# A change to a kernel

A Trainium2 kernel in raw Bass for eight cores. Each change is traced through the code before it is run; then its result is given, and at the end why.

## The inputs

From the reference program:

~~~python
D_MODEL = 2048
BATCH = 1
SEQ = 512
DEPTH = 1
N_HEADS_A = 8
HEAD_DIM_A = 128
D_A = N_HEADS_A * HEAD_DIM_A
MOBA_BLOCK = 256
MOBA_TOPK = 3
Q_CHUNK = 32
N_BUCKETS = 32
MAX_DISTANCE = 128
N_HEADS_B = 8
QK_DIM_B = 128
V_DIM_B = 128
D_B_QK = N_HEADS_B * QK_DIM_B
D_B = N_HEADS_B * V_DIM_B
RET_CHUNK = 128
ROT_BASE = 10000.0
D_PLE = 256
EPS = 1e-6
SPLIT_SIZES = (D_A, D_A, D_A, D_A, D_B_QK, D_B_QK, D_B, D_B, D_MODEL, D_MODEL)
D_IN = sum(SPLIT_SIZES)
kernel_name = 'hybrid_moba_retention_gated_block'
_drawn_inputs = setup_inputs
def setup_inputs(seed: int = 0) -> dict:
    key = jax.random.key(seed)
    ks = jax.random.split(key, 13)
    f32 = jnp.float32
    nrm = lambda k, shape, s: jax.random.normal(k, shape, f32) * s
    return {
        'x': nrm(ks[0], (BATCH, SEQ, D_MODEL), 1.0),
        'p': nrm(ks[1], (DEPTH, BATCH, SEQ, D_PLE), 1.0),
        'g_mix': 1.0 + nrm(ks[2], (DEPTH, D_MODEL), 0.02),
        'w_in': nrm(ks[3], (DEPTH, D_MODEL, D_IN), D_MODEL ** -0.5),
        'w_a': nrm(ks[4], (DEPTH, D_A, D_MODEL), D_A ** -0.5),
        'w_b': nrm(ks[5], (DEPTH, D_B, D_MODEL), D_B ** -0.5),
        'w_out': nrm(ks[6], (DEPTH, D_MODEL, D_MODEL), D_MODEL ** -0.5),
        'g_ple': 1.0 + nrm(ks[7], (DEPTH, D_MODEL), 0.02),
        'w_ple_gate': nrm(ks[8], (DEPTH, D_MODEL, D_MODEL), D_MODEL ** -0.5),
        'w_ple_proj': nrm(ks[9], (DEPTH, D_PLE, D_MODEL), D_PLE ** -0.5),
        'rel_bias': nrm(ks[10], (N_BUCKETS, N_HEADS_A), 0.5),
        'g_final': 1.0 + nrm(ks[11], (D_MODEL,), 0.02),
    }
def setup_inputs(seed=0):
    import zlib
    import numpy as np
    out = dict(_drawn_inputs(seed))
    spreads = {}
    factors = {'g_mix': 4.705, 'g_ple': 8.0, 'rel_bias': 3.112, 'g_final': 2.905}
    for name, (base, spread) in spreads.items():
        noise = np.random.default_rng([zlib.crc32(name.encode()), seed]).standard_normal(out[name].shape)
        drawn = base * np.exp(spread * noise) if base else spread * noise
        out[name] = __import__('jax').numpy.asarray(drawn.astype(out[name].dtype))
    for name, factor in factors.items():
        out[name] = (out[name] * factor).astype(out[name].dtype)
    return out
~~~

## The kernel

This version passes the check below. Parts that the changes do not touch are left out, as marked.

~~~python
from contextlib import ExitStack
import numpy as np
import concourse.bass as bass
from concourse import mybir
CORES = 8
P = 128
S, D = 512, 2048
NH, DH = 8, 128
D_A = NH * DH
D_PLE = 256
EPS = 1e-6
BUCKETS, MAX_DISTANCE = 32, 128
BLOCK = 256
ROT_BASE = 10000.0
MASK = -1.0e30
BIG = 1.0e38
KT = D // P
TT = S // P
OWN = S // CORES
PER = OWN // TT
CH = 512
STEP = 2 * CH
PAIRS = NH // 2
CHUNKS = KT // 2
REV = S + PER
WIDTH = [(TT - kt) * P for kt in range(TT)]
SEEN = [sum(WIDTH[:kt]) for kt in range(TT + 1)]
F32, F32R = mybir.dt.float32, mybir.dt.float32r
ACT = mybir.ActivationFunctionType
ALU = mybir.AluOpType
AX = mybir.AxisListType
COPY = ACT.Copy
SCALE = float(DH) ** -0.5
UNITS = [("q_b", "h", KT), ("q_a", "h", KT), ("z_b", "h", KT), ("z_a", "h", KT), ("g_b0", "h", KT), ("g_b1", "h", KT),
# ... lines 35 to 37 left out
UNIT = {name: i for i, (name, *_) in enumerate(UNITS)}
ACC = {"q_b": 4, "q_a": 5, "z_b": 4, "z_a": 5, "g_b0": 4, "g_b1": 4, "g_a0": 4, "g_a1": 4, "ple0": 4, "ple1": 4, "b0": 4,
       "b1": 5, "a0": 0, "a1": 2, "out0": 4, "out1": 5, "gate0": 0, "gate1": 3}
TURN_BANK, SCORE_BANK, FOLD_BANK, MEAN_BANK = 6, 7, 5, 2
Y_BANK = 7, 1
RING = 9
HIS = 3
CTX_RING = 4
BEHIND = 2
X_SLOTS, EXTRA_SLOTS = 16, 4
LONG = {"own_turn": 1.5, "own": 0.87, "keys": 5.6, "fold": 1.2, "scores_a": 3.85, "ctx": 2.0, "val": 0.9,
        "unit_turn": 0.65, "scores_b": 1.0, "turn_b": 0.6, "turn_a": 0.55, "x_rms": 2.0, "y_turn": 0.6}
DRAWN_OUT, DRAWN_OUT_END = 1.06, 180.0
BLOCK_LONG = 1.53
BLOCKS = "own", "keys", "fold", "val", "xT", "xn"
LEAD = 4.0
SPLIT_AHEAD = 4
BLOCK_AHEAD = 3
SOFT = (0.0, 3.0, 0.8, 2.4), (3.0, 3.0, 0.8, 2.4), (5.6, 2.4, 0.8, 2.0), (7.6, 2.0, 0.8, 2.0)
KEPT = 6
class Plan:
    def __init__(self):
        self.entries, self.due = [], []
        self.pe, self.dma, self.s = 9.0, 3.0, 0
        self.own = []
        self.hold, self.keep = False, 0
    def emit(self, kind, *rest):
        if kind in BLOCKS:
            self.entries.append((kind, self.s) + rest)
            self.s += 1
            self.dma += BLOCK_LONG
        else:
            self.entries.append((kind,) + rest)
        self.pe += LONG.get(kind, 0.0) * (DRAWN_OUT if self.pe < DRAWN_OUT_END else 1.0)
    def flush(self, everything=False):
        while self.due and (everything or self.due[0][0] <= self.pe):
            _, (entry, *later) = self.due.pop(0)
            self.emit(*entry)
            if later:
                self.chain(*later)
    def chain(self, first, *later):
        delay, *entry = first
        self.due.append((self.pe + delay, (entry,) + later))
        self.due.sort(key=lambda d: d[0])
    def job(self, delay, *entry):
        self.chain((delay,) + entry)
    def step(self, kind, *rest, behind=()):
        self.emit(kind, *rest)
        for entry in behind:
            self.emit(*entry)
        self.hold = False
        self.flush()
    def split(self, *block):
        at, passed = len(self.entries), 0
        while at and self.entries[at - 1][0] not in ("keys", "x_square", "split") and passed < SPLIT_AHEAD:
            at -= 1
            passed += self.entries[at][0] in BLOCKS
        self.entries.insert(at, ("split",) + block)
    def want(self, *names):
        for name in names:
            self.own += [(UNIT[name], k) for k in range(UNITS[UNIT[name]][2])]
    def own_step(self):
        u, k = self.own.pop(0)
        self.emit("own", u, k)
        name, _, steps = UNITS[u]
        if k == steps - 1:
            self.hold = True
            self.emit("unit_out", u)
            if name[:2] == "q_" or name[0] == "a" or name[:3] == "out":
                self.chain((1.4, "unit_turn", u), (0.0, "unit_in", u))
            if name[:4] == "gate":
                self.job(1.0, "unit_in", u)
        self.flush()
    def fill(self, most=99, least=0):
        n = 0
        while len(self.own) > self.keep and n < most and (n < least or (not self.hold and self.dma + BLOCK_LONG <= self.pe - LEAD)):
            self.own_step()
            n += 1
def make_plan():
    plan = Plan()
    step, job, fill = plan.step, plan.job, plan.fill
    plan.emit("load", "gains")
    plan.want("q_b", "q_a", "z_b", "z_a", "g_b0", "g_b1", "g_a0", "g_a1", "ple0", "ple1")
    for k in range(CHUNKS):
        plan.split("xT", k)
        plan.split("keys", 0, k)
        plan.emit("xT", k)
        step("keys", 0, k, behind=[("x_square", k)])
        if k == 0:
            for name in ("eyes", "x_tok"):
                plan.emit("load", name)
            plan.dma += 1.6
            job(0.0, "own_scale")
            plan.emit("own_turn")
            job(0.0, "own_rms")
        if k == 3:
            plan.emit("load", "bias")
            plan.emit("load", "turn")
            plan.dma += 2.0
            job(0.0, "bias_row")
        if k == 5:
            plan.emit("load", "gap")
            plan.dma += 0.8
            plan.chain(*[(4.0, "decay_made", pair) for pair in range(PAIRS)])
        if k:
            fill()
# ... lines 144 to 164 left out
    def context(n):
        step("ctx", n)
        plan.emit("ctx_out", n)
    def fold(ft):
        step("fold", ft)
        plan.emit("fold_in", ft)
    values = []
    def value():
        if values:
            step("val", values.pop(0))
    def scores(c):
        plan.emit("xn", c)
        step("scores_a", c)
        plan.emit("split", "xn", c)
# ... lines 179 to 181 left out
        fold(2 * c + 1)
        fill(least=1)
        if c:
            scores(c - 1)
    fill(least=2)
    scores(CHUNKS - 1)
    for b in range(TT):
        soft, exp, norm, turn = SOFT[b]
        plan.chain((soft, "soft", b), (exp, "exp", b), (norm, "norm", b), (turn, "turn_a", b), (0.0, "p_a", b))
    for j in range(CHUNKS + BEHIND):
        while values:
            fill(most=2)
            value()
# ... lines 195 to 198 left out
            plan.want("b0", "b1")
            plan.keep = KEPT
        if j < CHUNKS:
            values += [2 * j, 2 * j + 1]
        if j >= BEHIND:
            if j == BEHIND:
                assert ("p_a", TT - 1) in plan.entries
            values += [KT + 2 * (j - BEHIND), KT + 2 * (j - BEHIND) + 1]
        for n in values:
            context(n)
    fill()
    while values:
        value()
# ... lines 212 to 214 left out
    plan.flush(everything=True)
# ... lines 216 to 220 left out
        plan.own = [(u, k) for half in range(2) for u in pair for k in range(half * KT // 2, (half + 1) * KT // 2)]
# ... lines 222 to 226 left out
    plan.flush(everything=True)
    plan.emit("finish")
    return plan.entries
def queue_order(plan):
    order = []
    for e in plan:
        if e[0] in BLOCKS or e[0] == "load":
            at, passed = len(order), 0
            while e[0] in ("xT", "keys") and at and order[at - 1][0] == "own" and passed < BLOCK_AHEAD:
                at, passed = at - 1, passed + 1
            order.insert(at, e)
    return order
PLAN = make_plan()
QUEUE = queue_order(PLAN)
STREAM = [e for e in PLAN if e[0] in BLOCKS]
WEIGHTS = [e for e in STREAM if e[0] not in ("xT", "xn")]
W_OF = {(e[0],) + e[2:]: w for w, e in enumerate(WEIGHTS)}
S_OF = {(e[0],) + e[2:]: e[1] for e in STREAM}
CTX_OF = {e[1]: i for i, e in enumerate(e for e in PLAN if e[0] == "ctx")}
SPLIT_OF = {e[1:]: n for n, e in enumerate(e for e in PLAN if e[0] == "split")}
RING_SLOT = X_SLOTS
HI_SLOT = RING_SLOT + RING
EXTRA_SLOT = HI_SLOT + HIS
SLOTS = EXTRA_SLOT + EXTRA_SLOTS
def share_slots():
    lands, highs = {}, {}
    free = [(RING_SLOT + i, None) for i in range(RING)]
    high = [(HI_SLOT + i, None) for i in range(HIS)]
    queue = [e[1] for e in QUEUE if e[0] in BLOCKS]
    def give():
        while free and queue:
            lands[queue.pop(0)] = free.pop(0)
    splits_left = 2 * CHUNKS
    for e in PLAN:
        give()
        if e[0] == "split" and S_OF[e[1:]] not in lands:
            raise ValueError(f"{e} comes before a slot for its block")
        if e[0] == "split" and e[1] == "keys":
            highs[S_OF[e[1:]]] = high.pop(0)
            splits_left -= 1
        if e[0] in ("own", "fold", "val", "keys"):
            former = "step", W_OF[(e[0],) + e[2:]]
            free.append((lands[e[1]][0], former))
            if e[0] == "keys":
                (high if len(high) < splits_left else free).append((highs[e[1]][0], former))
        elif e[0] == "split" and e[1] in ("xT", "xn"):
            free.append((lands[S_OF[e[1:]]][0], (e[1], e[2])))
        elif e[0] == "scores_a" and e[1] == CHUNKS - 1:
            free += [(EXTRA_SLOT + i, ("scores_a", e[1])) for i in range(EXTRA_SLOTS)]
        elif e[0] == "ctx" and e[1] >= KT and e[1] % 2:
            i = (e[1] - KT) // 2
            free += [(i, ("ctx", e[1])), (CHUNKS + i, ("ctx", e[1]))]
    give()
    return lands, highs
LANDS, HIGHS = share_slots()
LANDINGS = {s: 1 + sum(LANDS[t][0] == LANDS[s][0] for t in before) for before, s in
            ((order[:i], s) for order in [[e[1] for e in QUEUE if e[0] in BLOCKS]] for i, s in enumerate(order))}
def own_positions(core):
    i, tile = np.arange(OWN) // TT, np.arange(OWN) % TT
    return P * (TT - 1 - tile) + PER * core + PER - 1 - i
def shape_constants(core):
# ... lines 288 to 303 left out
    gap = np.tile(np.where(diff >= 0, diff, BIG).astype(f), (2, 1))
    log_gamma = np.repeat(np.log(gamma).astype(f).reshape(PAIRS, 2).T, OWN, axis=0)
    eye, own = np.eye(P, dtype=f), np.eye(OWN, dtype=f)
    turn = np.stack([cos, sin], axis=1)
    eyes = np.concatenate([eye, np.tile(own, (2, 2)), log_gamma], axis=1)
# ... lines 309 to 311 left out
def hybrid_block(nc, w_stream, x_t, x_n, x_tok, p_own, gains, g_final, rel_bias, c_onehot, c_mask, c_turn, c_turn_own,
                 c_gap, c_eyes, c_halves, out):
    bias_row = nc.dram_tensor("bias_row", [NH, REV], F32)
    top = [(nc.sbuf_base + 31) // 32 * 32]
    def place(name, shape, dt=F32):
        offset = top[0]
        top[0] += (4 * int(np.prod(shape[1:])) + 31) // 32 * 32
        assert top[0] <= nc.sbuf_usable_end, (name, top[0], nc.sbuf_usable_end)
        return nc.alloc_sbuf_tensor_at(name, shape, dt, offset=offset), offset
    def overlay(base, size):
        used = [0]
        def put(name, shape, dt=F32):
            offset = base + used[0]
            used[0] += 4 * int(np.prod(shape[1:]))
            assert used[0] <= size, (name, used[0], size)
            return nc.alloc_sbuf_tensor_at(name, shape, dt, offset=offset)
        return put
    KIB = 1024
    xT_hi, x_at = place("xT_hi", [P, KT, S], F32R)
    xT_lo, _ = place("xT_lo", [P, KT, S], F32R)
    over_x = overlay(x_at, 64 * KIB)
    xn_hi, xn_lo = over_x("xn_hi", [P, KT, TT, P], F32R), over_x("xn_lo", [P, KT, TT, P], F32R)
    place("ring", [P, RING + HIS, STEP])
    qk_hi, qk_at = place("qk_hi", [P, 2, 2, CH], F32R)
    qk_lo, _ = place("qk_lo", [P, 2, 2, CH], F32R)
    x_sq = overlay(qk_at, 16 * KIB)("x_sq", [P, 3, STEP])
    over_slots, over_raw = overlay(x_at, 4 * STEP * SLOTS), overlay(x_at, 4 * STEP * SLOTS)
    slots = [over_slots(f"slot{i}", [P, STEP], F32R) for i in range(SLOTS)]
    raw = [over_raw(f"raw{i}", [P, STEP]) for i in range(SLOTS)]
    k_rot, k_at = place("k_rot", [P, 4, S])
    k_swap, _ = place("k_swap", [P, 4, S])
    turn_sb, _ = place("turn_sb", [P, 2, S])
    cos_sb, sin_sb = turn_sb[:, 0, :], turn_sb[:, 1, :]
    over_k = overlay(k_at, 20 * KIB)
    pA_hi, pA_lo = over_k("pA_hi", [P, SEEN[TT]], F32R), over_k("pA_lo", [P, SEEN[TT]], F32R)
    pB_hi, pB_at = place("pB_hi", [P, SEEN[TT]], F32R)
    pB_lo, _ = place("pB_lo", [P, SEEN[TT]], F32R)
    over_bias = overlay(pB_at, 10 * KIB)
    onehot, mask_row = over_bias("onehot", [BUCKETS, REV]), over_bias("mask_row", [NH, REV])
    bias_vec, rel_sb = over_bias("bias_vec", [NH, REV]), over_bias("rel_sb", [BUCKETS, NH])
    decay, decay_at = place("decay", [P, PAIRS, S])
    probs_a = overlay(decay_at, 8 * KIB)("probs_a", [P, SEEN[TT]])
    table, _ = place("table", [P, S])
    ctx_sb, _ = place("ctx_sb", [P, CTX_RING, CH])
    h, _ = place("h", [P, KT, OWN])
    x_row, _ = place("x_row", [P, 2, CH])
    t_ga, _ = place("t_ga", [P, 2, CH])
    t_gb, _ = place("t_gb", [P, 2, CH])
    ple, _ = place("ple", [P, 2, CH])
    z_a, _ = place("z_a", [P, CH])
    z_b, _ = place("z_b", [P, CH])
    q_a, _ = place("q_a", [P, NH, OWN])
    q_b, _ = place("q_b", [P, NH, OWN])
    y_a, y_a_at = place("y_a", [P, NH, OWN])
    q_swap = overlay(y_a_at, 2 * KIB)("q_swap", [P, NH, OWN])
    y_b, _ = place("y_b", [P, NH, OWN])
    nat, _ = place("nat", [P, 2, CH])
    probs, probs_at = place("probs", [P, S])
    y_row = overlay(probs_at, 2 * KIB)("y_row", [P, CH])
    gap = overlay(probs_at, 2 * KIB)("gap", [P, S])
    inv_x, _ = place("inv_x", [P, S])
    over_tail = overlay(k_at, 20 * KIB)
    m_f, x1_f = over_tail("m_f", [P, KT, OWN]), over_tail("x1_f", [P, KT, OWN])
    x1, x2 = over_tail("x1", [P, 2, CH]), over_tail("x2", [P, 2, CH])
    x2_g = over_tail("x2_g", [P, 2, CH])
    over_tail_b = overlay(pB_at, 10 * KIB)
    result, gate_t = over_tail_b("result", [P, 2, CH]), over_tail_b("gate_t", [P, 2, CH])
    over_decay = overlay(decay_at, 8 * KIB)
    junk, g_sb = over_decay("junk", [P, 2, CH]), over_decay("g_sb", [2, 2, CH])
    x_junk = overlay(decay_at, 8 * KIB)("x_junk", [P, 2, CH])
    p_sb, _ = place("p_sb", [P, 2, OWN])
    eyes, _ = place("eyes", [P, 2 * P + PAIRS])
    ident, join, log_gamma = eyes[:, 0:P], eyes[:, P:2 * P], eyes[:, 2 * P:]
    halves_sb, _ = place("halves_sb", [2, P])
    ones, _ = place("ones", [P, P])
    g_cols, _ = place("g_cols", [P, 2, KT])
    gmix_col, gple_col = g_cols[:, 0, :], g_cols[:, 1, :]
    turn_own, _ = place("turn_own", [P, 2, OWN])
    cos_own, sin_own = turn_own[:, 0, :], turn_own[:, 1, :]
    eps_col, _ = place("eps_col", [P, 1])
    own_ss, _ = place("own_ss", [P, 1])
    inv_own, _ = place("inv_own", [P, 1])
    inv_half, _ = place("inv_half", [P, 1])
    inv_quarter, _ = place("inv_quarter", [P, 1])
    inv_scale, _ = place("inv_scale", [P, 1])
    gate_sum, _ = place("gate_sum", [P, 1])
    finite, _ = place("finite", [P, 1])
    cap, _ = place("cap", [P, 1])
    neg_max, _ = place("neg_max", [P, TT])
    row_sum, _ = place("row_sum", [P, TT])
    row_inv, _ = place("row_inv", [P, TT])
    y_ss, _ = place("y_ss", [P, PAIRS])
    y_inv, _ = place("y_inv", [P, PAIRS])
    x1_ss, _ = place("x1_ss", [P, 2])
    x2_ss, _ = place("x2_ss", [P, 2])
    inv1, _ = place("inv1", [P, 1])
    inv1_half, _ = place("inv1_half", [P, 1])
    inv2, _ = place("inv2", [P, 1])
    root_warm, _ = place("root_warm", [P, 1])
    with ExitStack() as ctx:
        bank = [ctx.enter_context(nc.psum_tensor(f"bank{i}", [P, CH], F32)) for i in range(8)]
# ... lines 413 to 416 left out
        def sem(name):
            return ctx.enter_context(nc.semaphore(name))
# ... lines 419 to 425 left out
        xT_first, hi_ready, lo_ready, step_done = sem("xT_first"), sem("hi_ready"), sem("lo_ready"), sem("step_done")
# ... lines 427 to 432 left out
        nat_ready, unit_turned = sem("nat_ready"), sem("unit_turned")
# ... lines 434 to 436 left out
        k_swapped, k_cos, k_sin, k_rotated = sem("k_swapped"), sem("k_cos"), sem("k_sin"), sem("k_rotated")
        scores_b_done, probs_b_ready, p_b_turned = sem("scores_b_done"), sem("probs_b_ready"), sem("p_b_turned")
# ... lines 439 to 452 left out
        gate_tanh, gate_added, x2_ready, x2_squared, x2_scaled = (sem("gate_tanh"), sem("gate_added"), sem("x2_ready"),
                                                                  sem("x2_squared"), sem("x2_scaled"))
        x2_summed, x2_root, inv2_ready, result_ready = sem("x2_summed"), sem("x2_root"), sem("inv2_ready"), sem("result_ready")
        out_stored = sem("out_stored")
        block = ctx.enter_context(nc.Block())
        def blocks(tile):
            return tile.rearrange("p (b t) -> p b t", t=OWN)
        def tiles(row):
            return row.rearrange("p (j c) -> p j c", c=P)
        def per_token(row):
            return row.unsqueeze(1).broadcast_to([P, NH, OWN])
        def raw_of(s):
            return raw[LANDS[s][0]][:, :]
        def landing(s):
            return raw_landed[LANDS[s][0]], 16 * LANDINGS[s]
        def raw_wait(eng, s):
            semaphore, value = landing(s)
            eng.wait_ge(semaphore, value)
        def acc_of(unit):
            return bank[ACC[UNITS[unit][0]]]
# ... lines 473 to 476 left out
        def unit_done(eng, unit):
            eng.wait_ge(step_done, W_OF["own", unit, UNITS[unit][2] - 1] + 1)
        def context_bank(n):
            return bank[((3, FOLD_BANK), (0, 2))[n // KT][n % 2]]
        turn_units = [e[1] for e in PLAN if e[0] == "unit_turn"]
        def parts_of(kind, *rest):
            if kind == "xT":
                k = rest[0]
                return [t[:, 2 * k:2 * k + 2, :].rearrange("p k n -> p (k n)") for t in (xT_hi, xT_lo)]
            if kind == "xn":
                k = rest[0]
                return [t[:, 2 * k:2 * k + 2, :, :].rearrange("p k t n -> p (k t n)") for t in (xn_hi, xn_lo)]
            s = S_OF[(kind,) + rest]
            return slots[HIGHS[s][0]][:, :], slots[LANDS[s][0]][:, :]
        def pB_part(weights, kt, pair):
            n = TT - kt
            part = weights[:, SEEN[kt]:SEEN[kt] + n * P].rearrange("p (b h t) -> p h b t", b=n, h=NH)
            return part[:, 2 * pair:2 * pair + 2, :, :]
        def turned_pair(kt):
            n = TT - kt
            part = score_bank[:, kt * P:(kt + 1) * P].rearrange("p (h t b) -> p h b t", h=2, b=TT)
            return part[:, :, 0:n, :]
        def folded(ft):
            return fold_banks[ft % 2][:, :].rearrange("p (n b) -> p b n", b=TT)
        def pA_part(weights, kt, b):
            return weights[:, SEEN[kt] + b * P:SEEN[kt] + (b + 1) * P]
        @block.sync
        def _(sp):
            def slot_empty(former):
                if former is None:
                    return
                kind, i = former
                if kind == "step":
                    sp.wait_ge(step_done, i + 1)
                elif kind == "scores_a":
                    sp.wait_ge(scores_a_done, i + 1)
                elif kind == "ctx":
                    sp.wait_ge(ctx_done, CTX_OF[i] + 1)
                else:
                    sp.wait_ge(lo_ready, SPLIT_OF[kind, i] + 1)
                    if kind == "xT":
                        sp.wait_ge(x_squared, i + 1)
            for e in QUEUE:
                kind = e[0]
                if kind in BLOCKS:
                    s = e[1]
                    slot_empty(LANDS[s][1])
                    if kind == "xT":
                        src = x_t[e[2]]
                    elif kind == "xn":
                        src = x_n[e[2]]
                    else:
                        src = w_stream[W_OF[(kind,) + e[2:]]]
                    semaphore, _ = landing(s)
                    sp.dma_start(raw_of(s), src).then_inc(semaphore, 16)
                elif kind == "load":
                    what = e[1]
                    if what == "gains":
                        sp.dma_start(g_cols[:, :, :], gains).then_inc(gains_landed, 16)
                    elif what == "eyes":
                        sp.dma_start(eyes[:, :], c_eyes).then_inc(eyes_landed, 16)
                        sp.dma_start(halves_sb[:, :], c_halves).then_inc(eyes_landed, 16)
                    elif what == "x_tok":
                        sp.dma_start(x_row[:, :, :], x_tok).then_inc(row_landed, 16)
                    elif what == "bias":
                        sp.dma_start(rel_sb[:, :], rel_bias).then_inc(bias_in_landed, 16)
                        sp.dma_start(onehot[:, :], c_onehot).then_inc(bias_in_landed, 16)
                        sp.dma_start(mask_row[:, :], c_mask).then_inc(bias_in_landed, 16)
                        sp.dma_start(p_sb[:, :, :], p_own).then_inc(p_landed, 16)
                    elif what == "turn":
                        sp.dma_start(turn_sb[:, :, :], c_turn).then_inc(turn_landed, 16)
                        sp.dma_start(turn_own[:, :, :], c_turn_own).then_inc(turn_landed, 16)
                    elif what == "gap":
                        sp.dma_start(gap[:, :], c_gap).then_inc(gap_landed, 16)
                    elif what == "bias_table":
                        sp.wait_ge(bias_stored, 16)
                        for head in range(NH):
                            sp.dma_start(table[head * PER:(head + 1) * PER, :],
                                         bass.AP(bias_row, head * REV, [[1, PER], [1, S]])).then_inc(table_landed, 16)
                    elif what == "g_rows":
                        sp.wait_ge(p_a_turned, TT)
                        sp.dma_start(g_sb[:, :, :].rearrange("p u c -> p (u c)"), g_final).then_inc(rows_landed, 16)
            for u in range(2):
                sp.wait_ge(result_ready, u + 1)
                sp.dma_start(out[:, u, :], result[:, u, :]).then_inc(out_stored, 16)
            sp.wait_ge(out_stored, 32)
        @block.gpsimd
        def _(pool):
            pool.wait_ge(inv_x_ready, 1)
            for pair in range(PAIRS):
                pool.wait_ge(decay_made, pair + 1)
                for i in range(2):
                    if i:
                        pool.wait_ge(decay_scaled, 2 * pair + 1)
                    pool.tensor_tensor(decay[:, pair, :], decay[:, pair, :], inv_x[:, :], ALU.mult
                                       ).then_inc(decay_scaled, 1)
        @block.tensor
        def _(pe):
            def passes(acc, st_hi, st_lo, mv_hi, mv_lo, first, last):
                pe.matmul(acc, st_hi, mv_hi, start=first, stop=False)
                pe.matmul(acc, st_hi, mv_lo, start=False, stop=False)
                return pe.matmul(acc, st_lo, mv_hi, start=False, stop=last)
            def split_ready(*what):
                pe.wait_ge(hi_ready, SPLIT_OF[what] + 1)
                pe.wait_ge(lo_ready, SPLIT_OF[what] + 1)
            def halves(acc, st, left, right, first, last):
                pe.matmul(acc[0:OWN, :], st, left, start=first, stop=last)
                return pe.matmul(acc[OWN:P, :], st, right, start=first, stop=last)
            def key_bank_empty(n):
                pe.wait_ge(k_cos, n + 1)
                pe.wait_ge(k_swapped, 2 * (n + 1))
            def own_step(s, u, k):
                name, operand, steps = UNITS[u]
                if k == 0:
                    former = [other for other, *_ in UNITS[:u] if ACC[other] == ACC[name]]
                    if former:
                        pe.wait_ge(*emptied[former[-1]])
                    elif name == "q_a":
                        pe.wait_ge(bias_added, 2)
                    if name in ("b1", "a0", "a1", "gate1"):
                        pe.wait_ge(ctx_ready, 2 * KT)
                    if operand == "h":
                        pe.wait_ge(h_ready, 2)
                    elif operand == "p":
                        pe.wait_ge(p_landed, 16)
                    elif operand in ("y_a", "y_b"):
                        pe.wait_ge(y_ready, 1 if operand == "y_b" else 2)
                if operand == "m" and k in (0, KT // 2):
                    pe.wait_ge(m_ready, 1 if k == 0 else 2)
                if operand == "x1" and k in (0, KT // 2):
                    pe.wait_ge(x1_f_ready, 1 if k == 0 else 2)
                raw_wait(pe, s)
                st = {"h": h, "p": p_sb, "y_a": y_a, "y_b": y_b, "m": m_f, "x1": x1_f}[operand]
                halves(acc_of(u), st[:, k, :], raw_of(s)[:, 0:CH], raw_of(s)[:, CH:], k == 0, k == steps - 1
                       ).then_inc(step_done, 1)
# ... lines 612 to 640 left out
            def scores_a_step(c):
                pe.wait_ge(qk_lo_ready, 2 * (c + 1))
                if c == 0:
                    key_bank_empty(7)
                for f in range(2):
                    ft = 2 * c + f
                    hi, lo = tiles(qk_hi[:, c % 2, f, :]), tiles(qk_lo[:, c % 2, f, :])
                    for b in range(TT):
                        w = WIDTH[b]
                        mm = passes(moba[b], hi[:, b, :], lo[:, b, :], xT_hi[:, ft, 0:w], xT_lo[:, ft, 0:w],
                                    ft == 0 and b < 3, ft == KT - 1 and b != 1)
                mm.then_inc(scores_a_done, 1)
            def ctx_bank(n):
                return context_bank(n)
# ... lines 655 to 690 left out
            def turn_row(row, to=turn_bank):
                for j in range(4):
                    mm = pe.transpose(to[:, j * P:(j + 1) * P], row[:, j * P:(j + 1) * P], ident)
                return mm
# ... lines 695 to 819 left out
        def _(act):
            act.wait_ge(consts_set, 2)
            act.activation(root_warm[:, :], eps_col[:, :], ACT.Square)
            for e in PLAN:
# ... lines 824 to 869 left out
                elif kind == "unit_out":
# ... lines 871 to 873 left out
                    if name in ("q_b", "q_a"):
                        unit_done(act, u)
                        act.wait_ge(inv_cols_ready, 3)
                        act.activation(nat[:, u, :], acc, COPY, scale=inv_scale[:, 0:1]).then_inc(nat_ready, 1)
                    elif name in ("z_a", "z_b"):
                        unit_done(act, u)
# ... lines 880 to 882 left out
                    elif name[:2] == "g_":
                        unit_done(act, u)
                        tanh = t_ga if name[2] == "a" else t_gb
                        act.activation(tanh[:, int(name[3]), :], acc, ACT.Tanh, scale=inv_half[:, 0:1]).then_inc(g_ready, 1)
                    elif name[:3] == "ple":
                        unit_done(act, u)
                        act.activation(ple[:, int(name[3]), :], acc, COPY, scale=0.5).then_inc(ple_ready, 1)
                    elif name[:3] == "out":
                        i = int(name[3])
                        act.wait_ge(x1_ready, i + 1)
                        act.wait_ge(y_squared, 1)
                        act.activation(junk[:, i, :], x1[:, i, :], ACT.Square, accum_out=x1_ss[:, i:i + 1]).then_inc(x1_squared, 1)
                    elif name[:4] == "gate":
                        i = int(name[4])
                        unit_done(act, u)
                        act.wait_ge(inv1_half_ready, 1)
                        act.activation(gate_t[:, i, :], acc, ACT.Tanh, scale=inv1_half[:, 0:1]).then_inc(gate_tanh, 1)
                        if i:
                            act.activation(root_warm[:, :], eps_col[:, :], ACT.Sqrt)
                elif kind == "unit_in":
                    u = e[1]
                    name = UNITS[u][0]
                    if name in ("q_b", "q_a"):
                        act.wait_ge(unit_turned, turn_units.index(u) + 1)
                        if name == "q_a":
                            act.activation(q_a[:, :, :], blocks(turn_bank[:, :]), COPY).then_inc(q_a_ready, 1)
                        else:
                            act.wait_ge(q_cos, 1)
# ... lines 911 to 913 left out
                    elif name in ("a0", "a1"):
                        i = int(name[1])
                        act.wait_ge(unit_turned, turn_units.index(u) + 1)
                        act.activation(m_f[:, i * NH:(i + 1) * NH, :], blocks(turn_bank[:, :]), COPY).then_inc(m_ready, 1)
                    elif name[:4] == "gate":
                        i = int(name[4])
                        act.wait_ge(x2_ready, i + 1)
                        act.wait_ge(x1_squared, 2)
                        act.activation(junk[:, i, :], x2[:, i, :], ACT.Square, accum_out=x2_ss[:, i:i + 1]).then_inc(x2_squared, 1)
                elif kind == "k_turn":
                    half, j = e[1:]
                    n = 4 * half + j
                    if half:
                        act.wait_ge(k_rotated, j + 1)
                    act.wait_ge(k_cos, n + 1)
                    for to, at in ((0, 64), (64, 0)):
# ... lines 930 to 991 left out
        def _(dve):
            dve.memset(eps_col[:, :], EPS).then_inc(consts_set, 1)
            dve.memset(ones[:, :], 1.0).then_inc(consts_set, 1)
            for e in PLAN:
# ... lines 996 to 1049 left out
                elif kind == "unit_out":
# ... lines 1051 to 1064 left out
                    elif name in ("a0", "a1"):
# ... lines 1066 to 1071 left out
                        dve.wait_ge(b_gated, i + 1)
                        dve.tensor_tensor(t_ga[:, i, :], t_ga[:, i, :], t_gb[:, i, :], ALU.add).then_inc(merged_ready, 1)
                    elif name[:3] == "out":
                        i = int(name[3])
                        unit_done(dve, u)
                        dve.tensor_tensor(x1[:, i, :], x_row[:, i, :], acc, ALU.add).then_inc(x1_ready, 1)
                elif kind == "unit_in":
                    u = e[1]
                    name = UNITS[u][0]
                    if name == "q_b":
                        dve.wait_ge(unit_turned, turn_units.index(u) + 1)
                        dve.wait_ge(turn_landed, 32)
                        dve.tensor_tensor(q_b[:, :, :], blocks(turn_bank[:, :]), per_token(cos_own), ALU.mult
                                          ).then_inc(q_cos, 1)
                        dve.wait_ge(q_swapped, 2)
                        dve.tensor_tensor(q_swap[:, :, :], q_swap[:, :, :], per_token(sin_own), ALU.mult).then_inc(q_sin, 1)
                        dve.wait_ge(q_cos, 1)
                        dve.wait_ge(q_sin, 1)
                        dve.tensor_tensor(q_b[:, :, :], q_b[:, :, :], q_swap[:, :, :], ALU.add).then_inc(q_rotated, 1)
                    elif name[:3] == "out":
                        i = int(name[3])
                        dve.wait_ge(unit_turned, turn_units.index(u) + 1)
                        dve.tensor_tensor(x1_f[:, i * NH:(i + 1) * NH, :], blocks(turn_bank[:, :]),
                                          gple_col[:, i * NH:(i + 1) * NH].unsqueeze(2).broadcast_to([P, NH, OWN]), ALU.mult
                                          ).then_inc(x1_f_ready, 1)
                    elif name[:4] == "gate":
                        i = int(name[4])
                        dve.wait_ge(gate_tanh, i + 1)
                        dve.wait_ge(ple_ready, 2)
                        dve.scalar_tensor_tensor(out=gate_t[:, i, :], in0=gate_t[:, i, :], scalar=1.0, in1=ple[:, i, :],
                                                 op0=ALU.add, op1=ALU.mult).then_inc(gate_added, 1)
                        dve.wait_ge(gate_added, i + 1)
                        dve.tensor_tensor(x2[:, i, :], x1[:, i, :], gate_t[:, i, :], ALU.add).then_inc(x2_ready, 1)
                        dve.wait_ge(x2_ready, i + 1)
                        dve.wait_ge(rows_spread, i + 1)
                        dve.tensor_tensor(x2_g[:, i, :], x2[:, i, :], bank[ACC["out0"] + i][:, :], ALU.mult).then_inc(x2_scaled, 1)
                elif kind == "k_turn":
                    half, j = e[1:]
                    dve.wait_ge(step_done, W_OF["keys", half, CHUNKS - 1] + 1)
                    dve.wait_ge(turn_landed, 32)
                    if half:
                        dve.wait_ge(scores_b_done, 1 + j // 2)
                    dve.tensor_tensor(k_rot[:, j, :], key_banks[j][:, :], cos_sb, ALU.mult).then_inc(k_cos, 1)
                elif kind == "k_sum":
                    half, j = e[1:]
                    n = 4 * half + j
                    dve.wait_ge(k_swapped, 2 * (n + 1))
                    dve.tensor_tensor(k_swap[:, j, :], k_swap[:, j, :], sin_sb, ALU.mult).then_inc(k_sin, 1)
                    dve.wait_ge(k_cos, n + 1)
                    dve.wait_ge(k_sin, n + 1)
                    dve.tensor_tensor(k_rot[:, j, :], k_rot[:, j, :], k_swap[:, j, :], ALU.add).then_inc(k_rotated, 1)
                elif kind == "decay":
                    pair = e[1]
                    dve.wait_ge(scores_b_done, pair + 1)
                    dve.wait_ge(decay_scaled, 2 * pair + 2)
                    if pair:
                        dve.wait_ge(p_b_turned, pair)
                    dve.tensor_tensor(probs[:, :], score_bank[:, :], decay[:, pair, :], ALU.mult).then_inc(probs_b_ready, 1)
                elif kind == "p_b":
                    pair = e[1]
# ... lines 1132 to 1182 left out
                elif kind == "y_out":
                    br = e[1]
                    dve.wait_ge(step_done, W_OF["val", br * KT + KT - 1] + 1)
                    dve.wait_ge(z_ready, 2)
                    dve.wait_ge(y_turned if br else y_squared, 1)
                    dve.scalar_tensor_tensor(out=y_row[:, :], in0=bank[Y_BANK[br]][:, :], scalar=inv_quarter[:, 0:1],
                                             in1=(z_a if br else z_b)[:, :], op0=ALU.mult, op1=ALU.mult).then_inc(y_gated, 1)
                    if br == 0:
                        dve.wait_ge(y_root, 1)
# ... lines 1192 to 1194 left out
                        dve.tensor_tensor(tiles(y_row[:, :]), tiles(y_row[:, :]),
                                          y_inv[:, :].unsqueeze(2).broadcast_to([P, PAIRS, P]), ALU.mult).then_inc(y_normed, 1)
                elif kind == "x1_rms":
                    dve.wait_ge(x1_root, 1)
                    dve.reciprocal(inv1[:, :], inv1[:, :]).then_inc(inv1_ready, 1)
                    dve.wait_ge(inv1_ready, 1)
                    dve.tensor_scalar(inv1_half[:, :], inv1[:, :], 0.5, None, ALU.mult).then_inc(inv1_half_ready, 1)
                elif kind == "finish":
                    dve.wait_ge(x2_root, 1)
                    dve.reciprocal(inv2[:, :], inv2[:, :]).then_inc(inv2_ready, 1)
                    dve.wait_ge(inv2_ready, 1)
                    dve.wait_ge(x2_scaled, 2)
                    for i in range(2):
                        dve.tensor_scalar(result[:, i, :], x2_g[:, i, :], inv2[:, 0:1], None, ALU.mult
                                          ).then_inc(result_ready, 1)
def own_columns(w):
    return w.reshape(P, 4, 2, P).transpose(0, 2, 1, 3).reshape(P, STEP)
def stream_blocks(w_in, w_a, w_b, w_out, w_pg, w_pp):
    at = {name: i * D_A for i, name in enumerate(["q_a", "k_a", "v_a", "z_a", "q_b", "k_b", "v_b", "z_b"])}
    at["g_a"], at["g_b"] = 8 * D_A, 8 * D_A + D
# ... lines 1215 to 1242 left out
def to_rows(x):
    return np.ascontiguousarray(x.reshape(OWN, 2, 4, 2, P).transpose(3, 0, 1, 2, 4).reshape(P, 2, CH))
def unpack(rows):
    return rows.reshape(2, OWN, 2, 4, P).transpose(1, 2, 3, 0, 4).reshape(OWN, D)
def kernel(**inputs):
# ... lines 1248 to 1271 left out
    args = {name: nc.dram_tensor(f"in_{name}", a.shape, F32, kind="ExternalInput").ap() for name, a in maps[0].items()}
    out = nc.dram_tensor("out", [P, 2, CH], F32, kind="ExternalOutput").ap()
    hybrid_block(nc, out=out, **args)
    arrays = [{f"in_{name}": a for name, a in m.items()} for m in maps]
    result = run_bass_kernel_spmd(nc, arrays, core_ids=list(range(CORES)))
# ... lines 1277 to 1281 left out
~~~

## The check

Each version is built for the chip and then run in the instruction-level simulator with its race detector on. The run must end, and the outputs must be finite and agree with the reference within bounds. A version can fail by a data race, a semaphore race, a deadlock, NaN or inf, wrong values, a read of memory that it has not written, or a refusal by the build. The simulator fills memory that was never written with NaN and refuses most reads of bytes that still belong to an earlier tile.

## Change 1, to the kernel above

~~~diff
--- before.py
+++ after.py
@@ -47,14 +47,15 @@
 X_SLOTS, EXTRA_SLOTS = 16, 4
 LONG = {"own_turn": 1.5, "own": 0.87, "keys": 5.6, "fold": 1.2, "scores_a": 3.85, "ctx": 2.0, "val": 0.9,
         "unit_turn": 0.65, "scores_b": 1.0, "turn_b": 0.6, "turn_a": 0.55, "x_rms": 2.0, "y_turn": 0.6}
-DRAWN_OUT, DRAWN_OUT_END = 1.06, 180.0
-BLOCK_LONG = 1.53
+DRAWN_OUT, DRAWN_OUT_END = 1.16, 190.0
+BLOCK_LONG = 1.57
 BLOCKS = "own", "keys", "fold", "val", "xT", "xn"
 LEAD = 4.0
 SPLIT_AHEAD = 4
 BLOCK_AHEAD = 3
 SOFT = (0.0, 3.0, 0.8, 2.4), (3.0, 3.0, 0.8, 2.4), (5.6, 2.4, 0.8, 2.0), (7.6, 2.0, 0.8, 2.0)
 KEPT = 6
+RESERVE = 14
 class Plan:
     def __init__(self):
         self.entries, self.due = [], []
@@ -116,6 +117,7 @@
 def make_plan():
     plan = Plan()
     step, job, fill = plan.step, plan.job, plan.fill
+    plan.keep = RESERVE
     plan.emit("load", "gains")
     plan.want("q_b", "q_a", "z_b", "z_a", "g_b0", "g_b1", "g_a0", "g_a1", "ple0", "ple1")
     for k in range(CHUNKS):
@@ -185,6 +187,7 @@
             scores(c - 1)
     fill(least=2)
     scores(CHUNKS - 1)
+    plan.keep = 0
     for b in range(TT):
         soft, exp, norm, turn = SOFT[b]
         plan.chain((soft, "soft", b), (exp, "exp", b), (norm, "norm", b), (turn, "turn_a", b), (0.0, "p_a", b))
@@ -202,6 +205,8 @@
             values += [2 * j, 2 * j + 1]
         if j >= BEHIND:
             if j == BEHIND:
+                while ("p_a", TT - 1) not in plan.entries:
+                    plan.own_step()
                 assert ("p_a", TT - 1) in plan.entries
             values += [KT + 2 * (j - BEHIND), KT + 2 * (j - BEHIND) + 1]
         for n in values:
@@ -244,10 +249,14 @@
 S_OF = {(e[0],) + e[2:]: e[1] for e in STREAM}
 CTX_OF = {e[1]: i for i, e in enumerate(e for e in PLAN if e[0] == "ctx")}
 SPLIT_OF = {e[1:]: n for n, e in enumerate(e for e in PLAN if e[0] == "split")}
+LAST_H = [e[2:] for e in STREAM if e[0] == "own" and UNITS[e[2]][1] == "h"][-1]
 RING_SLOT = X_SLOTS
 HI_SLOT = RING_SLOT + RING
 EXTRA_SLOT = HI_SLOT + HIS
-SLOTS = EXTRA_SLOT + EXTRA_SLOTS
+NAT_SLOT = EXTRA_SLOT + EXTRA_SLOTS
+TURN_SLOT = NAT_SLOT + 1
+QUERY_SLOT = TURN_SLOT + 2
+OWN_SLOT = QUERY_SLOT + 1
 def share_slots():
     lands, highs = {}, {}
     free = [(RING_SLOT + i, None) for i in range(RING)]
@@ -267,11 +276,18 @@
         if e[0] in ("own", "fold", "val", "keys"):
             former = "step", W_OF[(e[0],) + e[2:]]
             free.append((lands[e[1]][0], former))
+            if e[0] == "own" and e[2:] == LAST_H:
+                free.append((OWN_SLOT, former))
             if e[0] == "keys":
                 (high if len(high) < splits_left else free).append((highs[e[1]][0], former))
         elif e[0] == "split" and e[1] in ("xT", "xn"):
             free.append((lands[S_OF[e[1:]]][0], (e[1], e[2])))
+        elif e == ("unit_turn", UNIT["q_a"]):
+            free.append((NAT_SLOT, ("unit_turn", 2)))
+        elif e == ("k_sum", 1, 3):
+            free += [(TURN_SLOT + i, ("k_sum", NH)) for i in range(2)]
         elif e[0] == "scores_a" and e[1] == CHUNKS - 1:
+            free.append((QUERY_SLOT, ("queries", 0)))
             free += [(EXTRA_SLOT + i, ("scores_a", e[1])) for i in range(EXTRA_SLOTS)]
         elif e[0] == "ctx" and e[1] >= KT and e[1] % 2:
             i = (e[1] - KT) // 2
@@ -335,9 +351,13 @@
     qk_hi, qk_at = place("qk_hi", [P, 2, 2, CH], F32R)
     qk_lo, _ = place("qk_lo", [P, 2, 2, CH], F32R)
     x_sq = overlay(qk_at, 16 * KIB)("x_sq", [P, 3, STEP])
-    over_slots, over_raw = overlay(x_at, 4 * STEP * SLOTS), overlay(x_at, 4 * STEP * SLOTS)
-    slots = [over_slots(f"slot{i}", [P, STEP], F32R) for i in range(SLOTS)]
-    raw = [over_raw(f"raw{i}", [P, STEP]) for i in range(SLOTS)]
+    slots, raw = [], []
+    def landing_slots(base, size, count):
+        over_slots, over_raw = overlay(base, size), overlay(base, size)
+        for _ in range(count):
+            slots.append(over_slots(f"slot{len(slots)}", [P, STEP], F32R))
+            raw.append(over_raw(f"raw{len(raw)}", [P, STEP]))
+    landing_slots(x_at, 4 * STEP * NAT_SLOT, NAT_SLOT)
     k_rot, k_at = place("k_rot", [P, 4, S])
     k_swap, _ = place("k_swap", [P, 4, S])
     turn_sb, _ = place("turn_sb", [P, 2, S])
@@ -353,29 +373,30 @@
     probs_a = overlay(decay_at, 8 * KIB)("probs_a", [P, SEEN[TT]])
     table, _ = place("table", [P, S])
     ctx_sb, _ = place("ctx_sb", [P, CTX_RING, CH])
-    h, _ = place("h", [P, KT, OWN])
+    h, h_at = place("h", [P, KT, OWN])
     x_row, _ = place("x_row", [P, 2, CH])
     t_ga, _ = place("t_ga", [P, 2, CH])
     t_gb, _ = place("t_gb", [P, 2, CH])
     ple, _ = place("ple", [P, 2, CH])
     z_a, _ = place("z_a", [P, CH])
     z_b, _ = place("z_b", [P, CH])
-    q_a, _ = place("q_a", [P, NH, OWN])
+    q_a, q_at = place("q_a", [P, NH, OWN])
     q_b, _ = place("q_b", [P, NH, OWN])
     y_a, y_a_at = place("y_a", [P, NH, OWN])
     q_swap = overlay(y_a_at, 2 * KIB)("q_swap", [P, NH, OWN])
     y_b, _ = place("y_b", [P, NH, OWN])
-    nat, _ = place("nat", [P, 2, CH])
+    nat, nat_at = place("nat", [P, 2, CH])
+    landing_slots(nat_at, 4 * KIB, 1)
+    landing_slots(k_at + 10 * KIB, 8 * KIB, 2)
+    landing_slots(q_at, 4 * KIB, 1)
+    landing_slots(h_at, 4 * KIB, 1)
     probs, probs_at = place("probs", [P, S])
     y_row = overlay(probs_at, 2 * KIB)("y_row", [P, CH])
     gap = overlay(probs_at, 2 * KIB)("gap", [P, S])
     inv_x, _ = place("inv_x", [P, S])
-    over_tail = overlay(k_at, 20 * KIB)
+    over_tail = overlay(k_at, 8 * KIB)
     m_f, x1_f = over_tail("m_f", [P, KT, OWN]), over_tail("x1_f", [P, KT, OWN])
-    x1, x2 = over_tail("x1", [P, 2, CH]), over_tail("x2", [P, 2, CH])
-    x2_g = over_tail("x2_g", [P, 2, CH])
-    over_tail_b = overlay(pB_at, 10 * KIB)
-    result, gate_t = over_tail_b("result", [P, 2, CH]), over_tail_b("gate_t", [P, 2, CH])
+    x1, x2, x2_g = x_row, t_gb, ple
     over_decay = overlay(decay_at, 8 * KIB)
     junk, g_sb = over_decay("junk", [P, 2, CH]), over_decay("g_sb", [2, 2, CH])
     x_junk = overlay(decay_at, 8 * KIB)("x_junk", [P, 2, CH])
@@ -512,6 +533,13 @@
                     sp.wait_ge(scores_a_done, i + 1)
                 elif kind == "ctx":
                     sp.wait_ge(ctx_done, CTX_OF[i] + 1)
+                elif kind == "unit_turn":
+                    sp.wait_ge(unit_turned, i)
+                elif kind == "k_sum":
+                    sp.wait_ge(k_rotated, i)
+                elif kind == "queries":
+                    sp.wait_ge(scores_b_done, PAIRS)
+                    sp.wait_ge(step_done, W_OF["fold", KT - 1] + 1)
                 else:
                     sp.wait_ge(lo_ready, SPLIT_OF[kind, i] + 1)
                     if kind == "xT":
@@ -558,7 +586,7 @@
                         sp.dma_start(g_sb[:, :, :].rearrange("p u c -> p (u c)"), g_final).then_inc(rows_landed, 16)
             for u in range(2):
                 sp.wait_ge(result_ready, u + 1)
-                sp.dma_start(out[:, u, :], result[:, u, :]).then_inc(out_stored, 16)
+                sp.dma_start(out[:, u, :], x2_g[:, u, :]).then_inc(out_stored, 16)
             sp.wait_ge(out_stored, 32)
         @block.gpsimd
         def _(pool):
@@ -896,7 +924,7 @@
                         i = int(name[4])
                         unit_done(act, u)
                         act.wait_ge(inv1_half_ready, 1)
-                        act.activation(gate_t[:, i, :], acc, ACT.Tanh, scale=inv1_half[:, 0:1]).then_inc(gate_tanh, 1)
+                        act.activation(x2[:, i, :], acc, ACT.Tanh, scale=inv1_half[:, 0:1]).then_inc(gate_tanh, 1)
                         if i:
                             act.activation(root_warm[:, :], eps_col[:, :], ACT.Sqrt)
                 elif kind == "unit_in":
@@ -1098,10 +1126,10 @@
                         i = int(name[4])
                         dve.wait_ge(gate_tanh, i + 1)
                         dve.wait_ge(ple_ready, 2)
-                        dve.scalar_tensor_tensor(out=gate_t[:, i, :], in0=gate_t[:, i, :], scalar=1.0, in1=ple[:, i, :],
+                        dve.scalar_tensor_tensor(out=x2[:, i, :], in0=x2[:, i, :], scalar=1.0, in1=ple[:, i, :],
                                                  op0=ALU.add, op1=ALU.mult).then_inc(gate_added, 1)
                         dve.wait_ge(gate_added, i + 1)
-                        dve.tensor_tensor(x2[:, i, :], x1[:, i, :], gate_t[:, i, :], ALU.add).then_inc(x2_ready, 1)
+                        dve.tensor_tensor(x2[:, i, :], x1[:, i, :], x2[:, i, :], ALU.add).then_inc(x2_ready, 1)
                         dve.wait_ge(x2_ready, i + 1)
                         dve.wait_ge(rows_spread, i + 1)
                         dve.tensor_tensor(x2_g[:, i, :], x2[:, i, :], bank[ACC["out0"] + i][:, :], ALU.mult).then_inc(x2_scaled, 1)
@@ -1205,7 +1233,7 @@
                     dve.wait_ge(inv2_ready, 1)
                     dve.wait_ge(x2_scaled, 2)
                     for i in range(2):
-                        dve.tensor_scalar(result[:, i, :], x2_g[:, i, :], inv2[:, 0:1], None, ALU.mult
+                        dve.tensor_scalar(x2_g[:, i, :], x2_g[:, i, :], inv2[:, 0:1], None, ALU.mult
                                           ).then_inc(result_ready, 1)
 def own_columns(w):
     return w.reshape(P, 4, 2, P).transpose(0, 2, 1, 3).reshape(P, STEP)
~~~

### Trace

**Step 1. The hunks in order.**
- Timing constants: `DRAWN_OUT` 1.06→1.16, its end 180→190, `BLOCK_LONG` 1.53→1.57. New `RESERVE = 14`. All steer `Plan`.
- `make_plan`: `plan.keep = RESERVE` at the start and 0 after the last `scores`. A `while` runs `own_step` before the `p_a` assert.
- Slot names: `SLOTS` goes. `NAT_SLOT` 32, `TURN_SLOT` 33 and 34, `QUERY_SLOT` 35, `OWN_SLOT` 36, and `LAST_H`.
- `share_slots`: new slots freed with formers `unit_turn`, `k_sum`, `queries` and a step.
- Allocation: `landing_slots` lays slots over the ring, `nat`, `k_at + 10 KiB`, `q_a`/`q_b` and `h`. `over_tail` shrinks to 8 KiB. `x1, x2, x2_g` become `x_row, t_gb, ple`; `result` and `gate_t` go.
- sync: three new waits, and the output DMA reads `x2_g`.
- ACT and DVE: the gate tanh now writes `x2`, and its add and the final scale work in place.

**Step 2. Slot geometry.** 16+9+3+4 = 32 slots of 4 KiB make 128 KiB, which equals xT_hi 32 + xT_lo 32 + ring 48 + qk 16. The append order nat, k (two), q, h gives 32, 33–34, 35, 36, as named. `nat` is 4 KiB, `q_a` plus `q_b` are 2+2 KiB, `h` is 16·64·4 = 4 KiB. The pair at `k_at` covers 10–18 KiB, above `pA_hi`/`pA_lo` (1280·4 = 5 KiB each, ending at 10) and `m_f`/`x1_f` (ending at 8). It crosses `k_swap` and `cos_sb`, not `sin_sb`. Sizes agree.

The definition of `raw_landed` is unprinted, so whether it names the removed `SLOTS` cannot be settled.

**Step 3. Who last reads the new slots?**
- `nat`: `unit_turned` ≥ 2 follows the turns of q_b and q_a, and PE had to wait for ACT's writes.
- `k_swap` and `cos_sb`: `k_rotated` ≥ 8 is the last `k_sum` add, itself behind `k_cos` and `k_sin`.
- `h`: `LAST_H` carries the step index of the final `h` unit, and PE completes matmuls in order.
- `q_a`, `q_b`: four `scores_b_done` and the last fold's `step_done`. `fold_step` is partly left out; the printed waits fit its use.

**Step 4. Tail aliases.** `x1` = `x_row + acc` overwrites `x_row` elementwise. Its early readers precede `h` and the row scale, hence the output units. The tanh into `t_gb` waits `inv1_half_ready`. That follows x1, the out matmuls, `m_ready`, the turn of the merged row, and so the last read in `t_ga + t_gb`. `x2_g` overwrites `ple[:, i]` only after `dve.wait_ge(gate_added, i + 1)`, which completes the read of `ple[:, i]`. The final scale waits `x2_scaled` 2, and the store waits `result_ready`. No hazard remains here.

**Step 5. Does the new timing move PE entries past something they need?** The order in `PLAN` is the program order of PE. One wait is sensitive to it, in `own_step`: `elif name == "q_a": pe.wait_ge(bias_added, 2)`. In the plan, `job(0.0, "bias_row")` is queued in `due` at k == 3, after `step("keys", 0, 3, …)` has already flushed. It is emitted only by the next `flush`. The next call is `if k: fill()`, whose `own_step` emits its `own` entry first and flushes last. So the question is which own step comes first in the fill at k = 3.

**Step 6. The former constants.** keys = 5.6·1.06 = 5.936, own = 0.922, own_turn = 1.59. A step is taken while `dma + 1.53 <= pe - 4`.
- k = 1: pe = 9+11.872+1.59 = 22.46, dma = 3+4·1.53+1.6 = 10.72. The condition is 0.608n ≤ 6.21, so 11 steps (n = 0..10).
- k = 2: pe base 28.40, dma base 13.78. 0.608n ≤ 9.09, so 15 steps in total.
- k = 3: pe base 34.33, dma base 18.84. 0.608·15 = 9.12 ≤ 9.96, so step 15 is taken. It is q_b's last (k = 15). Its flush emits `bias_row`, and `hold` ends the fill.

q_a starts later, behind `bias_row`. That explains why the former version works.

**Step 7. The new constants.** keys = 6.496, own = 1.0092, own_turn = 1.74, block = 1.57.
- k = 1: pe = 9+12.992+1.74 = 23.732, dma = 3+6.28+1.6 = 10.88. 12.45+1.57n ≤ 19.732+1.0092n means 0.5608n ≤ 7.282. n = 12 gives 6.73 and n = 13 gives 7.29, so 13 steps.
- k = 2: pe base 30.228, dma base 14.02. 0.5608n ≤ 10.638 allows n = 13, 14 and 15. Step 15 is q_b's last: `hold` becomes True and the fill stops with q_b complete, 16 steps in all.
- k = 3: `step` emits keys, clears `hold` and flushes q_b's `unit_turn`. Then the bias and turn loads add 2.0 to dma and `bias_row` enters `due`. `fill`: pe is at least 9+25.984+1.74+16.147 = 52.87, dma = 3+12.56+1.6+2.0+25.12 = 44.28. 45.85 ≤ 48.87 holds, `hold` is False, and 116 waiting steps exceed `keep` = 14.

The step taken is `("own", s, q_a, 0)`. Only afterwards does its flush emit `bias_row`. The order is inverted.

**Step 8. Does the inversion block PE?** q_a accumulates in bank 5 and has no former unit on that bank, so the branch with `bias_added` is taken. The wait guards bank 5 until the bias product is consumed, and the count of 2 fits REV = 520 columns in two pieces. The product of `onehot` and `rel_sb` is a matmul, so it belongs to PE. The handler of `bias_row` is unprinted, but it is the only printed plan entry for that work. PE reaches `own q_a 0`, waits for `bias_added` ≥ 2, and the matmul feeding that count stands later in the same PE stream. The Trainium skill's tensor engine page says MATMULs start and complete in program order, so nothing passes the wait. The bias DMA can land and still nothing moves. PE stops, the other engines starve, and sync's slots no longer empty.

**Step 9. Remaining places.** In the new `while`, contexts and values spend most of the `p_a` chain's delay, so an empty pop looks unlikely. The `queries` former needs only earlier scores and folds. Neither adds a fault.

**Step 10. Weighing.** The overlays and in-place tails close under printed waits. The fault is the retuned timing: q_b finishes one chunk early, and q_a's first step enters PE's stream ahead of `bias_row`, whose result it awaits. It follows from the plan's arithmetic and is the same on every schedule. The reservation is the unprinted PE handler of `bias_row`. The forecast is a deadlock early in the keys phase.

Verdict before the run: it deadlocks (chance of passing: 12 in 100).

### Result

The version deadlocked.

~~~text
DeadlockException: Deadlock detected!
simulate(): machine quiescent with 7 timeline(s) still parked — deadlock:
  Core 0: PE waits for DVE, DVE waits for PE.
  Core 0: PE is stuck at I-1044 (EventSemaphore, just before kernel.py:611): bias_added (Sem166) is 0 and must be >= 2. DVE I-3929 (TensorTensor, kernel.py:1073) would add 1, but DVE is stuck at it; 1 more instruction would add to it.
  Core 0: DVE is stuck at I-3929 (TensorTensor, kernel.py:1073): bias_mm (Sem165) is 0 and must be >= 1. PE I-1049 (Matmult, kernel.py:753) would add 1, but comes 4 instructions after I-1044, where PE is stuck; 1 more instruction would add to it.
  Core 0: PL is stuck at I-843 (EventSemaphore, just before kernel.py:599): inv_x_ready (Sem158) is 0 and must be >= 1. DVE I-4018 (Reciprocal, kernel.py:1077) would add 1, but comes 53 instructions after I-3929, where DVE is stuck.
  Core 0: ACT is stuck at I-3484 (DMACopy, kernel.py:893): bias_added (Sem166) is 0 and must be >= 2. DVE I-3929 (TensorTensor, kernel.py:1073) would add 1, but DVE is stuck at it; 1 more instruction would add to it.
  Core 0: SP is stuck at I-269 (DMACopy, kernel.py:559): step_done (Sem153) is 20 and must be >= 21. PE I-1046 (Matmult, kernel.py:612) would add 1, but comes 2 instructions after I-1044, where PE is stuck; 271 more instructions would add to it.
~~~

## Why change 1 failed

Another version passed the same check. Against the failing version:

~~~diff
--- before.py
+++ after.py
@@ -132,11 +132,14 @@
             job(0.0, "own_scale")
             plan.emit("own_turn")
             job(0.0, "own_rms")
+        if k == 1:
+            plan.emit("load", "bias")
+            plan.dma += 0.4
+        if k == 2:
+            job(0.0, "bias_row")
         if k == 3:
-            plan.emit("load", "bias")
             plan.emit("load", "turn")
-            plan.dma += 2.0
-            job(0.0, "bias_row")
+            plan.dma += 1.6
         if k == 5:
             plan.emit("load", "gap")
             plan.dma += 0.8
~~~

`own_step` makes `q_a`'s first step wait: `pe.wait_ge(bias_added, 2)`. With the new `DRAWN_OUT` 1.16 and `BLOCK_LONG` 1.57, `fill` takes 13 `q_b` steps at k = 1 and the last three at k = 2. At k = 3 `job(0.0, "bias_row")` only queues the entry. `fill` then emits `q_a` step 0, and only the flush ending that step emits `bias_row`. So PE is stuck at I-1044 while I-1049, the matmul that would raise `bias_mm`, stands 4 instructions later on PE. DVE I-3929 waits for `bias_mm` and cannot raise `bias_added`. SP sees `step_done` at 20: four keys steps plus sixteen `q_b` steps.

The same wait stands in the first passing kernel. There 15 steps were done after k = 2, and `q_b`'s last, at k = 3, flushed `bias_row` and set `hold`.

The repair moves `job(0.0, "bias_row")` to k = 2 and the bias load to k = 1. With 0.4 added to `dma`, k = 1 still takes 13 steps (0 to 12), and at k = 2 the flush of step 13 emits `bias_row` before `q_b` ends. This cures the order, by a margin in planned time.

The deciding rule is the code's wait ahead of its own producer, plus the tensor engine page's program order for MATMULs. A chip would hang too (not run).

The trace in hindsight. The forecast was right, by the right cause. Step 7 decided it: its counts of 13 and 16 steps recompute, and the message's `step_done` of 20 equals 16 own plus 4 keys. Steps 5 and 7 supplied the inversion, and step 8 showed that it blocks PE, but step 8's "REV = 520 columns" is false: `REV = S + PER` is 512 + 16 = 528, which still needs two pieces of at most 512. Step 1's "three new waits" on sync are three new branches with four `sp.wait_ge` calls, which changes nothing in the argument.

Step 8's PE handler for `bias_row` and step 7's 116 waiting steps rested on left-out lines; the message confirms the former through I-1049. Steps 2 and 9 left `raw_landed` and an empty pop open: the version built its plan and ran, so neither stopped it. Steps 3 and 4 concern accesses that this stalled run did not reach; the repaired version passed with them in the simulator.

To carry over. When cost constants steer the order in which a planner emits one engine's instructions, recount around each deferred job: its entry must precede every wait on that engine for what it produces. Here the job is emitted after the next own step, not before it.
